# A change to a kernel

A Trainium2 kernel in Tile. Each change is traced through the code before it is run; then its result is given, and at the end why.

## The inputs

From the reference program:

~~~python
D_MODEL = 1024
BATCH = 1
SEQ = 256
DEPTH = 2
HEAD_DIM = 64
GROUP_HEADS = 4
GROUP_WIDTH = GROUP_HEADS * HEAD_DIM
N_GROUPS = 4
D_MIX = N_GROUPS * GROUP_WIDTH
NSA_HEADS = GROUP_HEADS
GDN_HEADS = GROUP_HEADS
MLSTM_HEADS = GROUP_HEADS
CMP_STRIDE = 16
CMP_BLOCK = 2 * CMP_STRIDE
CMP_HIDDEN = 256
SLC_BLOCK = 64
N_SLC = 16
N_LOCAL_SLC = 2
WINDOW = 512
Q_BLOCK = 128
FORCE = 1e6
N_BUCKETS = 32
MAX_DISTANCE = 128
SC_WIDTH = 3
GDN_CONV = 4
GDN_CHUNK = 64
MLSTM_CHUNK = 64
D_FF = 2816
N_SUBLAYERS = 3
EPS = 1e-6
D_IN = sum(s for _, s in IN_LAYOUT)
kernel_name = "hymba_style_nsa_conv_gdn_mlstm_macaron"
~~~

The reference program's inputs, by name, type and shape:

~~~text
x: float32 [1, 256, 1024]
c: float32 [1, 1024]
ada_w: float32 [2, 1024, 9216]
ada_b: float32 [2, 9216]
norm_g: float32 [2, 3, 1024]
ffn1_w13: float32 [2, 1024, 5632]
ffn1_w2: float32 [2, 2816, 1024]
ffn2_w13: float32 [2, 1024, 5632]
ffn2_w2: float32 [2, 2816, 1024]
w_in: float32 [2, 1024, 3484]
b_in: float32 [2, 3484]
q_norm_g: float32 [2, 64]
k_norm_g: float32 [2, 64]
cmp_pos: float32 [2, 32, 64]
cmp_k_w1: float32 [2, 2048, 256]
cmp_k_w2: float32 [2, 256, 64]
cmp_v_w1: float32 [2, 2048, 256]
cmp_v_w2: float32 [2, 256, 64]
t5_table: float32 [32, 4]
sc_conv_w: float32 [2, 3, 256]
gdn_conv_w: float32 [2, 4, 768]
gdn_A_log: float32 [2, 4]
gdn_dt_bias: float32 [2, 4]
gdn_norm_g: float32 [2, 64]
mlstm_f_bias: float32 [2, 4]
mlstm_norm_g: float32 [2, 64]
mix_norm_g: float32 [2, 2, 256]
w_out: float32 [2, 1024, 1024]
~~~

## The kernel

This version passes the check below. Parts that the changes do not touch are left out, as marked.

~~~python
import math
from contextlib import ExitStack
import numpy as np
import concourse.bass as bass
import concourse.tile as tile
from concourse import mybir
from concourse._compat import with_exitstack
F32 = mybir.dt.float32
F32R = mybir.dt.float32r
AF = mybir.ActivationFunctionType
ALU = mybir.AluOpType
I32 = mybir.dt.int32
# ... lines 13 to 15 left out
D = 1024
T = 256
# ... lines 18 to 20 left out
KD = D // 128
# ... lines 22 to 37 left out
FEAT = [("k0", _half("c_k", 0)), ("k1", _half("c_k", 1)), ("q0", _half("c_q", 0)), ("q1", _half("c_q", 1)),
# ... lines 39 to 45 left out
FIDX = {n: i for i, (n, _) in enumerate(FEAT)}
# ... lines 47 to 59 left out
ADA_ORDER = []
# ... lines 61 to 100 left out
def _layout(i):
# ... lines 102 to 105 left out
    a["xT"] = np.ascontiguousarray(f["x"][0].T.reshape(KD, 128, T).transpose(1, 0, 2))
    a["cb"] = np.ascontiguousarray(np.broadcast_to(f["c"].reshape(1, D), (128, D)))
    aw = f["ada_w"].transpose(0, 2, 1).reshape(L, 3, 3, 8, 128, D)
    order = np.array(ADA_ORDER)
    aw = aw[:, order[:, 0], order[:, 1], order[:, 2]]
    a["adaw"] = np.ascontiguousarray(aw)
    for n in ("ffn1", "ffn2"):
        w = np.empty((L, NF, 3, 128, 8, 128), np.float32)
        for l in range(L):
            for h in range(2):
                w[l, :, h] = f[n + "_w13"][l][:, h * FF:(h + 1) * FF].reshape(KD, 128, NF, 128).transpose(2, 1, 0, 3)
            w[l, :, 2] = f[n + "_w2"][l].reshape(NF, 128, 8, 128)
        a[n] = w.reshape(L, NF, 3, 128, 1024)
    wi = f["w_in"].reshape(L, KD, 128, -1).transpose(0, 2, 1, 3)
    a["winf"] = np.stack([wi[:, :, :, c].reshape(L, 128, 1024) for _, c in FEAT], 1)
# ... lines 121 to 131 left out
    for l in range(L):
        put(l, "norm", f["norm_g"][l].reshape(24, 128).T)
        put(l, "ada", f["ada_b"][l].reshape(3, 3, 8, 128)[order[:, 0], order[:, 1], order[:, 2]].T)
        put(l, "bin", np.stack([f["b_in"][l][c] for _, c in FEAT], 1))
# ... lines 136 to 156 left out
def trunk(ctx: ExitStack, tc: tile.TileContext, a: dict, out: bass.AP, dbg=None):
    nc = tc.nc
    sync = nc.sync
    class InOrder:
# ... lines 161 to 164 left out
        def __getattr__(self, name):
            f = getattr(self.engine, name)
            def call(*args, **kw):
                r = f(*args, **kw)
                if self.on and name != "dma_start":
                    if self.last is not None:
                        order(r, self.last)
# ... lines 172 to 175 left out
    const = ctx.enter_context(tc.tile_pool(name="const", bufs=1))
    wk = ctx.enter_context(tc.tile_pool(name="wk", bufs=1))
    pp = ctx.enter_context(tc.tile_pool(name="pp", bufs=1, space=PSUM))
    dp = ctx.enter_context(tc.tile_pool(name="dp", bufs=1, space=DRAM))
    BUFS = {"tc": 8, "tp": 8, "td": 4, "ta": 5, "tk": 2, "ty": 4, "smc": 12, "sma5": 1, "smd": 12, "sma": 10, "raw": 4,
            "wh": 3, "wl": 3, "bg": 3, "bx": 3, "gp": 2, "th": 5}
    PBUFS = {"ab": 2, "c": 3, "y": 3}
    def mm(o, lhsT, rhs, start=True, stop=True):
        return pe.matmul(o, lhsT, rhs, start=start, stop=stop, skip_group_check=True)
    tr = pe.transpose
    def P(name, tag):
        return pp.tile([128, 512], F32, tag=tag, bufs=PBUFS[tag], name=name)
    def TT(name, tag, dtype=F32):
        return wk.tile([128, 512], dtype, tag=tag, bufs=BUFS[tag], name=name)
    def SM(shape, name, tag, dtype=F32):
        return wk.tile(shape, dtype, tag=tag, bufs=BUFS[tag], name=name)
    def BG(name, tag="bg"):
        return wk.tile([128, 1024], F32, tag=tag, bufs=BUFS[tag], name=name)
    def split_into(hi, lo, x, eng=dve):
        act.copy(hi, x)
        eng.tensor_tensor(lo, x, hi.bitcast(F32), op=ALU.subtract)
        return hi, lo
    def split(x, shape, name, tags, eng=dve):
        hi = wk.tile(shape, F32R, tag=tags[0], bufs=BUFS[tags[0]], name=name + "h")
        lo = wk.tile(shape, F32R, tag=tags[1], bufs=BUFS[tags[1]], name=name + "l")
        return split_into(hi, lo, x, eng)
    def split_y(x, name):
        t = wk.tile([128, 2, 512], F32R, tag="ty", bufs=BUFS["ty"], name=name)
        return split_into(t[:, 0], t[:, 1], x)
    unit_no = [0]
    def raw_unit(src, n, name, tag="raw"):
        r = BG(name, tag)[:, :n]
        sync.dma_start(r, src)
        return r
    def unit(src, n, name, wide=False, eng=dve, tag="raw"):
        i = unit_no[0] = unit_no[0] + 1
        r = raw_unit(src, n, name, tag)
        return split(r, [128, n], name, ("bg", "bx") if wide and i % 2 else ("wh", "wl"), eng)
    def mm3(o, a_, b_, ca, cb, start, stop):
        mm(o, a_[0][ca], b_[0][cb], start=start, stop=False)
        mm(o, a_[0][ca], b_[1][cb], start=False, stop=False)
        mm(o, a_[1][ca], b_[0][cb], start=False, stop=stop)
    def ROW(name, dtype=F32):
        return wk.tile([4, T], dtype, tag="th", bufs=BUFS["th"], name=name)
    def F(name, tag):
        return wk.tile([128, T], F32, tag=tag, bufs=BUFS[tag], name=name)
    def order(inst, after):
        tc.add_manual_dep(inst.ins, after.ins.name,
                          mybir.DependencyInfo(mybir.DependencyClass.NoSync, mybir.DependencyReason.DATA),
                          reason="issue order")
    def dump(n, t):
        if dbg is not None and n in dbg:
            sync.dma_start(dbg[n], t)
    xT = const.tile([128, KD, T], F32, name="xT")
    hH = const.tile([128, KD, T], F32R, name="hH")
    hL = const.tile([128, KD, T], F32R, name="hL")
    hT = (hH, hL)
# ... lines 233 to 245 left out
    def load_par(l, after=None):
        PAR[l] = wk.tile([128, NPL - NP0], F32, tag="par", bufs=1, name=f"par{l}")
        if after is not None:
            order(dve.memset(PAR[l][:, 0:1], 0.0), after)
# ... lines 250 to 286 left out
    def ada_load(q, tag):
        if ada_next[0] < 72 * L:
            l, i = divmod(ada_next[0], 72)
            ada_next[0] += 1
            w = BG(f"aw{l}_{i}", tag)
            q.dma_start(w, a["adaw"][l, i])
            ada_ahead.append((w, l, i))
    def ada_use(after=None, each=False):
        if not ada_ahead:
            return
        w, l, i = ada_ahead.pop(0)
        r = dve.scalar_tensor_tensor(w, w, 1.0, cond, op0=ALU.mult, op1=ALU.mult, accum_out=mod[:, l, i:i + 1])
        if after is not None:
            order(r, after)
# ... lines 301 to 311 left out
    def ada_step(n=1, after=None, q=pool, each=False, tag="ty"):
        for _ in range(n):
            ada_load(q, tag)
            ada_use(after, each)
# ... lines 316 to 323 left out
    def late_loads(after):
        load_par(0, after)
        order(dve.memset(cst[:, 128:129], 0.0), after)
# ... lines 327 to 330 left out
        for i in range(2):
            oh.append(TT(f"oh{i}", "tc")[:33])
            order(pool.memset(oh[i][:, 0:1], 0.0), after)
            pool.dma_start(oh[i], a["onehot"][:, 512 * i:512 * i + 512])
    def late_table(after):
        act.copy(cstR, cst[:, 0:384])
        dve.tensor_copy(Vb[:, :, 64], C("blk"))
        for i in range(2):
# ... lines 339 to 341 left out
            act.copy(s[:4], p[:4])
# ... lines 343 to 345 left out
        for g in range(2):
            cf.append(TT(f"cf{g}", "tc")[:15].rearrange("p (h t) -> p h t", h=2))
            pool.dma_start(cf[g], bass.AP(tensor=tab.tensor, offset=tab.offset + 224 + 1024 * g, ap=[[2032, 15], [512, 2], [1, T]]))
            pool.dma_start(BT[:, 2 * g:2 * g + 2], bass.AP(tensor=tabr.tensor, offset=tabr.offset + 127 + 1024 * g, ap=[[2047, 128], [512, 2], [1, T]]))
    def late_bias(after):
# ... lines 351 to 360 left out
    def par_consts(after):
        for l in range(L):
            order(dve.tensor_copy(nA[:, l], PA(l, "alog")), after)
# ... lines 364 to 366 left out
    def rsq(x, name, tag):
        shape = list(x.shape)
        y, t, p = (SM(shape, f"{name}_{c}", tag) for c in "ytp")
# ... lines 370 to 399 left out
    def summed(k):
        pool.tensor_tensor(norm["sq"][0], norm["sq"][0], norm["sq"].pop(k), op=ALU.add)
    hF = []
    def hf32(k):
        return hF[k // 4][:, k % 4]
    def early_activations(l, s):
        hF[:] = [wk.tile([128, 4, T + 1], F32, tag="ty", bufs=BUFS["ty"], name=f"hF{l}{s}{i}") for i in range(2)]
    def scaled(l, s, k):
        act.activation(hf32(k)[:, :T], xT[:, k], AF.Copy, scale=modA[:, l, s, k:k + 1])
    def shifts(l, s, k0=0, k1=KD):
        for k in range(k0, k1, 4):
            n = min(k1, k + 4) - k
            act.copy(hF[k // 4][:, k % 4:k % 4 + n, T:T + 1], modS[:, l, s, k:k + n, None])
    def normed_f(l, k):
        act.activation(hf32(k)[:, :T], hs.pop(k), AF.Identity, bias=modS[:, l, 1, k:k + 1])
    def token_sums(l, s, one=ones[:, 0:1], tag="y"):
        ms = norm["ms"] = P(f"ms{l}{s}", tag)
        sqs = list(norm["sq"].values())
# ... lines 418 to 427 left out
    def token_kept():
        act.copy(rsS, norm["rs"])
    hs = {}
    def normed_x(l, s, k):
        hs[k] = F(f"h{k}", "td")
        r = dve.scalar_tensor_tensor(hs[k], xT[:, k], modA[:, l, s, k:k + 1], rsS, op0=ALU.mult, op1=ALU.mult)
        if "ada" in norm:
            order(r, norm.pop("ada"))
    def normed_hi(l, s, k):
        act.activation(hH[:, k, :T], hs[k], AF.Identity, bias=modS[:, l, s, k:k + 1])
    def normed_lo(l, s, k):
        dve.scalar_tensor_tensor(hL[:, k, :T], hs.pop(k), modS[:, l, s, k:k + 1], hH[:, k, :T].bitcast(F32),
                                 op0=ALU.add, op1=ALU.subtract)
    def normed(l, s):
        for k in range(KD):
# ... lines 443 to 446 left out
        normed_lo(l, s, KD - 2)
        normed_lo(l, s, KD - 1)
    def early_banks():
        return [P(f"e{i}", ("c", "c", "c", "ab", "ab", "y")[i])[:, :T + 1] for i in range(6)]
    def early_step(ps, ws, group, k):
        for i in group:
            mm(ps[i], ws[i][:, 128 * k:128 * k + 128], hf32(k), start=(k == 0), stop=(k == KD - 1))
    def grown(p, l, s, d):
        c = d % 2
        dve.scalar_tensor_tensor(xT[:, d], p[:, c * T:c * T + T], modG[:, l, s, d:d + 1], xT[:, d],
                                 op0=ALU.mult, op1=ALU.add)
    def finish(y, last, l, s, nxt):
        if nxt is not None:
            early_activations(*nxt)
            shifts(*nxt)
        for e in (pe, dve):
            e.switch(True)
        for i in range(4):
            last(i)
        for d in range(KD):
            grown(y[d // 2], l, s, d)
            if nxt is None:
                sync.dma_start(out[:, d], xT[:, d])
            else:
                scaled(*nxt, d)
                square(d)
                if d:
                    summed(d)
    TAIL, AHEAD, PRE = 1, 2, 3
    ROOT, SPREAD = 9, 14
    ALL = slice(None)
    ETAG = {(0, 0): "raw", (0, 1): "raw", (1, 0): "wh", (1, 1): "wl", (2, 0): "bg", (2, 1): "bx"}
    class Half:
# ... lines 480 to 491 stand in the diff
        def high(self, f, i):
            h = self.piece(f, i, 0)
            self.part[f, i] = self.part[f, i], h
            act.copy(h, self.part[f, i][0])
        def low(self, f, i, eng):
            r, h = self.part.pop((f, i))
            o = self.piece(f, i, 1)
            eng.tensor_tensor(o, r, h.bitcast(F32), op=ALU.subtract)
            self.W[f, i] = h, o
        def unit(self, f, parts=range(3), eng=dve, tag="raw"):
            if f < NF:
                for i in parts:
                    self.load(f, i, tag)
                    self.high(f, i)
                    self.low(f, i, eng)
        def early(self, blocks, k):
            if self.e is None:
                self.e = early_banks()
            early_step(self.e, {b: self.W[b // 2, b % 2] for b in blocks}, blocks, k)
        def shift(self, f, h):
            if h == 0:
                self.sh[f] = SM([128, 2], f"sh{f}", "smd")
            dve.tensor_copy(self.sh[f][:, h:h + 1], self.e[2 * f + h][:, T:])
        def rooted(self, f, h):
            if h == 0:
# ... lines 517 to 523 left out
        def gated_hi(self, f):
            self.G[f] = wk.tile([128, 2, T], F32R, tag="tp", bufs=BUFS["tp"], name=f"g{f}")
            act.copy(self.G[f][:, 0], self.sl[f][:, :T])
        def gated_lo(self, f):
            g = self.G[f]
            dve.tensor_tensor(g[:, 1], self.sl.pop(f)[:, :T], g[:, 0].bitcast(F32), op=ALU.subtract)
            self.G[f] = g[:, 0], g[:, 1]
        def up(self, f, p, half, k, start):
            mm3(p[:, half * T:half * T + T], self.W[f, half], hT, (ALL, slice(128 * k, 128 * k + 128)), (ALL, k), start, k == KD - 1)
        def gated(self, f, p):
            sl = self.sl[f] = F(f"sl{f}", "td")
            act.activation(sl, p[:, :T], AF.Silu)
            r = dve.tensor_mul(sl, sl, p[:, T:])
            self.gated_hi(f)
            self.gated_lo(f)
            return r
        def down(self, f, d):
            mm3(self.y[d // 2][:, (d % 2) * T:(d % 2) * T + T], self.W[f, 2], self.G[f], (ALL, slice(128 * d, 128 * d + 128)),
                (ALL, ALL), f == 0 and d % 2 == 0, f == NF - 1)
# ... lines 543 to 546 left out
        def start(self, first):
            l, s = self.l, self.s
            if first:
# ... lines 550 to 556 left out
                for j in range(KD):
# ... lines 558 to 564 left out
                for k in range(KD):
# ... lines 566 to 568 left out
                    if k + 1 < KD:
                        self.rooted_x(k + 1)
                    self.modulated(k)
                    for b in range(2 * PRE + 2):
                        w = self.W[b // 2, b % 2][k // 4]
                        mm(self.e[b // 2][:, (b % 2) * T:(b % 2) * T + T], w[:, 128 * (k % 4):128 * (k % 4) + 128], hf32(k)[:, :T],
                           start=(k == 0 and b % 2 == 0), stop=(k == KD - 1))
                    if k + 1 < KD:
                        ada_use(each=True)
                    dve.tensor_tensor(hL[:, k], hf32(k)[:, :T], hH[:, k].bitcast(F32), op=ALU.subtract)
                self.unit(self.pre, range(2))
            else:
                for k in range(KD):
# ... lines 582 to 594 left out
            for f in range(PRE + 1 if first else 0):
                self.gated(f, self.e[f])
            for f in range(0 if first else PRE):
# ... lines 598 to 605 left out
            for f in range(self.pre + first, self.pre + 2):
# ... lines 607 to 609 left out
        def first_loads(self):
            last = [None]
            def queued(o, i):
                r = sync.dma_start(o, i)
                if last[0] is not None:
                    order(r, last[0])
                last[0] = r
            for f in range(PRE + 1):
                for i in range(2):
                    if f < 2:
                        self.W[f, i] = [TT(f"we{f}_{i}{c}", "tc") for c in range(2)]
                    else:
                        w = BG(f"we{f}_{i}", ("wh", "wl", "bg", "bx")[2 * f + i - 4])
                        self.W[f, i] = [w[:, 0:512], w[:, 512:1024]]
            def weights(c):
                o = 256 * (c % 2)
                for f in range(PRE + 1):
                    for i in range(2):
                        queued(self.W[f, i][c // 2][:, o:o + 256], self.src[self.l, f, i][:, 256 * c:256 * c + 256])
            for j in range(2):
                queued(xT[:, 4 * j:4 * j + 4], a["xT"][:, 4 * j:4 * j + 4])
            for k in range(KD):
                for j in range(2):
                    w = BG(f"aw0_{ada_next[0]}", "raw")
                    queued(w, a["adaw"][0, ada_next[0]])
                    ada_ahead.append((w, 0, ada_next[0]))
                    ada_next[0] += 1
                if k in (0, 1, 3):
                    weights({0: 0, 1: 1, 3: 2}[k])
                if k == 4:
                    weights(3)
        def rooted_x(self, k):
            dve.tensor_mul(hf32(k)[:, :T], xT[:, k], rsS)
        def modulated(self, k):
            l, s = self.l, self.s
            act.activation(hf32(k)[:, :T], hf32(k)[:, :T], AF.Identity, bias=modS[:, l, s, k:k + 1], scale=modA[:, l, s, k:k + 1])
            act.copy(hH[:, k], hf32(k)[:, :T])
        def run(self, n_ada, first=False):
            FT = ("c", "ab", "c", "c") if first else ("c", "c", "ab", "c")
            done = 0
            for f in range(self.pre, NF):
                self.unit(f + AHEAD, range(2))
                self.unit(f + AHEAD, range(2, 3), pool)
                p = P(f"ab{f}", FT[f % 4])
# ... lines 654 to 660 stand in the diff
                    LATE[f](g)
                if f == self.pre:
                    self.y = [P(f"y{i}", "y" if i < 3 else "ab") for i in range(4)]
                while done < max(f - 1 - (f == self.pre), 0) and done < NF - TAIL:
                    for d in range(8):
                        self.down(done, d)
                    done += 1
            while done < NF - TAIL:
                for d in range(8):
                    self.down(done, d)
                done += 1
    def mixer(l, a1, a2):
        held = {}
        def bcol(n):
            i = FIDX[n]
            return PA(l, "bin")[:, i:i + 1]
        def hbcol(n):
# ... lines 678 to 698 stand in the diff
            return act.activation(o, i, AF.Identity, bias=bcol(n))
        def tanh_half(o, i, n):
            return act.activation(o, i, AF.Tanh, bias=hbcol(n), scale=0.5)
        def hf(t, u):
            return t[:, u * T:u * T + T]
        def v2(t):
            return t.rearrange("p (j t) -> p j t", j=2)
        def v4(t):
            return t.rearrange("p (h i) -> p h i", h=4)
        def hr(u):
            return slice(64 * u, 64 * u + 64)
        def v8(t):
            return t.rearrange("p (t h d) -> p t h d", t=2, h=4)
        def turn_back(nt, name, tag):
            p = P(name, tag)
            for t in range(2):
                for j in range(2):
                    tr(p[:, j * T + t * 128:j * T + t * 128 + 128], nt[:, t * T + j * 128:t * T + j * 128 + 128], ident)
            return p
        negb = negR[:, None, :].to_broadcast([128, 4, 128])
        idb = ident[:, None, :].to_broadcast([128, 4, 128])
        def mb(n, w=128):
            return C(n)[:, None, :].to_broadcast([128, 4, w])
        tok = kr = qr = DQ = DK = og = zb = zS = cs = bs = None
        ALL = slice(None)
        Y, wo = {}, {}
        def outp(p, g, d, u, start, stop):
            mm(p[:, (d % 2) * T:(d % 2) * T + T], wo[g][u][:, 128 * d:128 * d + 128], Y[g][:, u * T:u * T + T], start, stop)
            if d == KD - 1:
                used(f"wo{2 * g + u}")
        def placed_on(n, u, o):
            nonlocal tok, kr, qr, DQ, DK, og, zb, zS, cs, bs
            m = n + str(u)
            if n == "k":
                kr = TT("kr", "tp") if u == 0 else kr
                biased(hf(kr, u), o, ("ksw", "kvc")[u])
            elif n == "aq":
                qr = TT("qr", "tp") if u == 0 else qr
                biased(hf(qr, u), o, m)
            elif n == "dq":
                DQ = TT("DQ", "tp") if u == 0 else DQ
                biased(hf(DQ, u), o, m)
            elif n == "dk":
                DK = TT("DK", "tp") if u == 0 else DK
                dve.tensor_scalar(hf(DK, u), o, bcol(m), 0.125, op0=ALU.add, op1=ALU.mult)
            elif n == "o":
                og = TT("og", "tp") if u == 0 else og
                tanh_half(hf(og, u), o, m)
            elif n == "z":
                zb, zS = (TT("zb", "td"), TT("zS", "tp")) if u == 0 else (zb, zS)
                biased(hf(zb, u), o, m)
                tanh_half(hf(zS, u), o, m)
            elif n == "c":
                cs = TT("cs", "tp") if u == 0 else cs
                biased(hf(cs, u), o, m)
            elif n == "x":
                dve.scalar_tensor_tensor(upad[:, u, 2:], o, bcol(m), hf(cs, u), op0=ALU.add, op1=ALU.mult)
            elif n == "b":
                bs = TT("bs", "tp") if u == 0 else bs
                biased(hf(bs, u), o, m)
        def dense(name):
            banks = held["banks"]
            if name[0] == "W":
                g = int(name[1])
                wo[g] = take(f"wo{2 * g}", f"wo{2 * g + 1}")
                if g == WORD[0]:
                    for d in range(8):
                        for u in range(2):
                            outp(po[d // 2], g, d, u, u == 0 and d % 2 == 0, False)
                            yield
                    return
                for i in range(4):
                    p = banks[f"{name}.{i}"] = P(f"pw{g}{i}", "ab")
# ... lines 772 to 780 stand in the diff
                    for t in range(2):
                        banks[f"td{t}"] = P(f"p_td{t}", "ab")
                c = NTA + 256
                for t in range(2):
                    for k in range(2):
                        mm(banks[f"td{t}"][:, :c], hf32(2 * u + k)[:, t * 128:t * 128 + 128], w[:, k * c:k * c + c],
                           start=(u == 0 and k == 0), stop=(u == 3 and k == 1))
                        if t and k:
                            used(name)
                        yield
                return
            if u == 0:
                banks[n] = P("hid" if n == "h" else f"p_{name}", "ab")
            p = banks[n]
            if n == "h":
                s, q = divmod(u, 4)
# ... lines 797 to 808 stand in the diff
        held["banks"], going = {}, {}
        def step(name, n=1):
            if name not in going:
                going[name] = dense(name)
            for _ in range(n):
                next(going[name], None)
        def token_major(t):
            nonlocal tok
            if tok is None:
                tok = wk.tile([128, 2, NTA], F32, tag="tok", name="tok")
            dve.tensor_add(tok[:, t], held["banks"][f"td{t}"][:, :NTA], PA(l, "tokb"))
        def token_major_v(t):
            dve.tensor_add(dvaug[:, t, :, 0:64], held["banks"][f"td{t}"][:, NTA:NTA + 256].rearrange("p (h d) -> p h d", h=4),
                           PA(l, "dvb").rearrange("p (h d) -> p h d", h=4))
        def placed_on_all(n):
            p = held["banks"].pop(n)
            if n[0] == "W":
                i = int(n[-1])
                grown(p, l, 1, 2 * i)
                grown(p, l, 1, 2 * i + 1)
            elif n == "h":
                held["hidS"] = wk.tile([128, 512], F32, tag="hid", bufs=1, name="hidS")
                act.copy(held["hidS"], p)
            else:
                for u in range(2):
                    placed_on(n, u, hf(p, u))
        for i, n in enumerate(("gn", "mn")):
            dve.tensor_scalar(hgn[:, l, i:i + 1], PA(l, n), 0.5, None, op0=ALU.mult)
# ... lines 837 to 843 stand in the diff
            n = ("k0", "k1", "q0", "q1", "v0", "v1")[j]
            if j % 2 == 0:
                cvs[n[0]] = TT("cv" + n[0], "tc")
            o = hf(cvs[n[0]], j % 2)
            sh = held["sh" + n] = SM([128, 1], "sh" + n, "smd")
            dve.tensor_mul(o, pe6[j][:, :T], rsS)
            dve.tensor_add(sh, pe6[j][:, T:], bcol(n))
        def padded(n, u):
            conv_in(n, u, held[f"sh{n}{u}"], hf(cvs[n], u))
        sil, cvs = {}, {}
        KQ = BG("KQ").rearrange("p (j c t) -> p j c t", j=2, c=2)
        def conv_in(n, u, bias, src):
            if u == 0:
                held["gp" + n] = wk.tile([128, 2, 3 + T], F32, tag="gp", bufs=BUFS["gp"], name="gp" + n)
                pool.memset(held["gp" + n][:, :, 0:3], 0.0)
            act.activation(held["gp" + n][:, u, 3:], src, AF.Identity, bias=bias)
        def taps(n, u):
            j = 2 * "kqv".index(n) + u
            gp, o = held["gp" + n], hf(cvs[n], u)
            w = PA(l, "gconv")[:, 4 * j:4 * j + 4]
            dve.tensor_scalar(o, gp[:, u, 0:T], w[:, 0:1], None, op0=ALU.mult)
            for i in range(1, 4):
                dve.scalar_tensor_tensor(o, gp[:, u, i:i + T], w[:, i:i + 1], o, op0=ALU.mult, op1=ALU.add)
        def tanh_of(n):
            sil[n] = v2(TT("silv", "tc")) if n == "v" else KQ[:, :, "kq".index(n), :]
            act.activation(sil[n], v2(cvs[n]), AF.Tanh, scale=0.5)
        def silu(n):
            dve.scalar_tensor_tensor(sil[n], sil[n], 1.0, v2(cvs[n]), op0=ALU.add, op1=ALU.mult)
        AP0 = [BG(f"AP0{q}", "bx").rearrange("p (u c i) -> p u c i", u=2, c=2) for q in range(2)]
        AP1 = BG("AP1", "bx").rearrange("p (h c i) -> p h c i", h=4, c=2)
# ... lines 874 to 891 left out
        W0 = v4(BG("W0"))
        W1 = v4(TT("W1", "td"))
        As, Ti, Tt, Qs = [None, None], [None, None], [None, None], [None, None]
        def four(name, lhs, rhs, plus=False):
            p = P(name, "c")
            for h in range(4):
                s = slice(h * 128, h * 128 + 128)
# ... lines 899 to 930 left out
        def inv_u(t):
            p_at[t] = P(f"at{t}", "c")
# ... lines 933 to 935 left out
        def inv_w(t):
            if level[t] == 128:
                Tt[t] = TT(f"Tt{t}", "tc")
                act.copy(Tt[t], p_at[t])
            else:
                Tt[t] = wk.tile([128, 2, 3 + T], F32, tag="gp", bufs=BUFS["gp"], name=f"Tt{t}")[:, 0, :T]
                act.copy(Tt[t], p_at[t][:, :T])
# ... lines 943 to 950 left out
        def inv_n(t):
            Tn[t] = TT(f"T{t}", "tc")
            act.copy(ordered(Tn[t], level[t], 1), halves(Ti[t][:, T:], level[t]))
# ... lines 954 to 985 left out
        def biases(b, t, u):
            n = 128 * (t + 1)
            if u == 0:
                E = v4(TT(f"E{b}{t}", "ta")) if t == 0 else v4(BG(f"E{b}{t}", "raw"))
# ... lines 990 to 1006 left out
        def kept(b, t, s):
            pt = Pts[b, t, s] = TT(f"pt{b}{t}{s}", "ta")
            act.copy(pt, held["et", b, t, s])
# ... lines 1010 to 1016 left out
        def early(group, k):
            early_step(pe6, W6, group, k)
            if k == KD - 1:
# ... lines 1020 to 1025 left out
        a1.last(0)
        a1.last(1)
        shifts(l, 1)
        grown(a1.y[0], l, 0, 0)
        scaled(l, 1, 0)
        grown(a1.y[0], l, 0, 1)
        a1.last(2)
        a1.last(3)
        grown(a1.y[1], l, 0, 2)
        square(0)
        grown(a1.y[1], l, 0, 3)
        square(1)
        grown(a1.y[2], l, 0, 4)
# ... lines 1039 to 1046 left out
        grown(a1.y[2], l, 0, 5)
        square(5)
        grown(a1.y[3], l, 0, 6)
# ... lines 1050 to 1055 left out
        grown(a1.y[3], l, 0, 7)
# ... lines 1057 to 1095 left out
        undone(2)
        normed_x(l, 1, 3)
        normed_x(l, 1, 1)
        normed_f(l, 1)
        undone(3)
        normed_f(l, 3)
        normed_x(l, 1, 2)
        normed_f(l, 4)
        normed_x(l, 1, 5)
        normed_f(l, 2)
        normed_f(l, 5)
        normed_x(l, 1, 6)
        normed_f(l, 6)
        normed_x(l, 1, 7)
        normed_f(l, 7)
        step("aq0", 2)
        undone(4)
        step("aq0", 2)
        step("aq0", 4)
        step("aq1", 2)
        padded("q", 0)
        undone(0)
        undone(5)
        step("aq1", 5)
        padded("q", 1)
        taps("q", 1)
# ... lines 1122 to 1128 stand in the diff
        ada_use()
        ada_load(sync, "raw")
# ... lines 1131 to 1136 stand in the diff
        step("td3", 4)
        ada_use()
        ada_load(sync, "raw")
        token_major(0)
        token_major_v(0)
        token_major(1)
        step("ksw")
        z8 = SM([128, 2, 8], "z8", "smc")
        dve.tensor_add(z8, tok[:, :, 0:8], PA(l, "dtf")[:, None, :].to_broadcast([128, 2, 8]))
        dve.tensor_scalar(z8[:, :, 4:8], z8[:, :, 4:8], -1.0, None, op0=ALU.mult)
        ex = SM([128, 2, 24], "ex", "smc")
        dve.scalar_tensor_tensor(ex[:, :, 0:8], z8, -1.0, z8, op0=ALU.mult, op1=ALU.min)
        dve.tensor_scalar(ex[:, :, 8:24], tok[:, :, 8:24], -1.0, 60.0, op0=ALU.mult, op1=ALU.min)
        token_major_v(1)
        step("ksw", 7)
# ... lines 1152 to 1157 stand in the diff
        ada_use()
        ada_load(sync, "raw")
        act.activation(ex, ex, AF.Exp)
        step("kvc")
        lt = SM([128, 2, 8], "lt", "smc")
        dve.tensor_scalar(lt, ex[:, :, 0:8], 2.0, None, op0=ALU.add)
        dve.reciprocal(lt, lt)
        dve.tensor_mul(lt, ex[:, :, 0:8], lt)
        lq = SM([128, 2, 8], "lq", "smc")
        dve.tensor_mul(lq, lt, lt)
        lp = SM([128, 2, 8], "lp", "smc")
        dve.tensor_scalar(lp, lq, ATANH[-1], None, op0=ALU.mult)
        for n in ATANH[-2::-1]:
            dve.scalar_tensor_tensor(lp, lp, n, lq, op0=ALU.add, op1=ALU.mult)
        dve.scalar_tensor_tensor(lp, lp, 1.0, lt, op0=ALU.add, op1=ALU.mult)
        sp = SM([128, 2, 8], "sp", "smc")
        dve.tensor_scalar(sp, z8, 0.0, None, op0=ALU.max)
        dve.scalar_tensor_tensor(sp, lp, 2.0, sp, op0=ALU.mult, op1=ALU.add)
        gl = SM([128, 2, 4], "gl", "smc")
        dve.tensor_mul(gl, sp[:, :, 0:4], nA[:, l, None, :].to_broadcast([128, 2, 4]))
        glh = SM([128, 2, 4], "glh", "smc", F32R)
        gll = SM([128, 2, 4], "gll", "smc", F32R)
        padded("k", 1)
        step("kvc")
        step("dq0", 2)
        step("dq0", 5)
        ada_use()
        ada_load(sync, "raw")
# ... lines 1186 to 1190 left out
        act.copy(glh, gl)
# ... lines 1192 to 1200 left out
        ada_load(sync, "raw")
# ... lines 1202 to 1206 left out
        dve.tensor_tensor(na, bb, tok[:, :, 24:28], op=ALU.subtract)
        dve.tensor_tensor(aa, tok[:, :, 24:28], bb, op=ALU.subtract)
# ... lines 1209 to 1216 left out
        dve.tensor_tensor(gll, gl, glh.bitcast(F32), op=ALU.subtract)
# ... lines 1218 to 1228 left out
        def decays(t):
            for g in (glh, gll):
                ugt = TT(f"ug{t}", "tc", F32R)
                pool.tensor_tensor(v4(ugt), utb, g[:, t, :, None].bitcast(F32).to_broadcast([128, 4, 128]), op=ALU.mult)
                ug[t].append(ugt)
# ... lines 1234 to 1236 left out
        ada_load(sync, "raw")
# ... lines 1238 to 1256 left out
        seg0 = BG("seg0").rearrange("p (h i) -> p h i", h=4)
# ... lines 1258 to 1270 left out
        placed_on_all("dq")
# ... lines 1272 to 1288 left out
        ada_load(sync, "raw")
# ... lines 1290 to 1305 left out
        MV = wk.tile([128, 2, 16, 32], F32, tag="ty", bufs=BUFS["ty"], name="MV")
        pool.memset(MV[:, :, :, 16:], 0.0)
        for s in range(2):
            for u in range(2):
                src = kr[64 * s:64 * s + 64, T:T + 256].rearrange("p (n c) -> p n c", c=16)
                for q in range(2):
                    dve.tensor_copy(MV[64 * u:64 * u + 64, s, 8 * q:8 * q + 8, 0:15],
                                    src[:, q:q + 15, u::2].rearrange("p n c -> p c n"))
# ... lines 1314 to 1322 left out
        ada_load(sync, "raw")
        act.copy(nMs[0], negM)
        step("c1", 3)
        kr_()
        for b in range(2):
            act.copy(KB[hr(1 - b), b], KB[hr(b), b])
# ... lines 1329 to 1341 left out
        ada_load(sync, "raw")
# ... lines 1343 to 1346 left out
        ada_load(sync, "raw")
# ... lines 1348 to 1363 left out
        ada_load(sync, "raw")
        step("h0")
        biases(0, 1, 1)
        dve.tensor_tensor(nMs[1], negM, nMs[0].bitcast(F32), op=ALU.subtract)
# ... lines 1368 to 1375 left out
        mm(p_mw2, identR, negb, start=False)
# ... lines 1377 to 1390 left out
        dve.tensor_tensor(em, p_nm[:, 0:8].rearrange("p (t h) -> p t h", t=2), bb, op=ALU.subtract)
# ... lines 1392 to 1400 left out
        ada_load(sync, "raw")
# ... lines 1402 to 1433 left out
        def taps_b(u):
            w = PA(l, "sconv")[:, 3 * u:3 * u + 3]
            o = hf(cs, u)
# ... lines 1437 to 1442 left out
        ada_load(sync, "raw")
# ... lines 1444 to 1459 left out
        ada_load(sync, "raw")
# ... lines 1461 to 1471 left out
        placed_on_all("dk")
# ... lines 1473 to 1491 left out
        ada_load(sync, "raw")
# ... lines 1493 to 1516 left out
        ada_load(sync, "raw")
# ... lines 1518 to 1546 left out
        ada_load(sync, "raw")
# ... lines 1548 to 1553 left out
        yB = wk.tile([128, 512], F32, tag="ty", bufs=BUFS["ty"], name="yB")
        for u in range(2):
            dve.scalar_tensor_tensor(hf(yB, u), hf(cs, u), PA(l, "mixb")[:, u:u + 1], p_rb, op0=ALU.mult, op1=ALU.mult)
# ... lines 1557 to 1596 left out
        ada_load(sync, "raw")
# ... lines 1598 to 1632 left out
        ada_load(sync, "raw")
# ... lines 1634 to 1664 left out
        inv_r(0)
        step("W1")
        inv_w(0)
        inv_t(0)
        inv_n(1)
        inv_v(1)
        placed_on_all("o")
        kc = SM([128, 15], "kc", "sma")
        dve.tensor_copy(kc, p_kc[:, 0:15])
        ks = SM([128, 15], "ks", "sma")
        dve.tensor_mul(ks, kc, kc)
        dve.tensor_tensor(Vb[:, :, 0:64], p_kc[:, None, 64:128].to_broadcast([128, 4, 64]),
                          C("blk")[:, :, None].to_broadcast([128, 4, 64]), op=ALU.mult)
        p_mc = P("msc", "y")
        mm(p_mc[:15, 0:1], ks[0:64], ones[0:64, 0:1])
        turned(0, 0, 0)
        inv_q(1)
        xk = SM([15, 1], "xk", "sma")
        dve.tensor_scalar(xk, p_mc[:15, 0:1], 1.0 / 64, EPS, op0=ALU.mult, op1=ALU.add)
        rk = rsq(xk, "rk", "sma")
        step("W1")
        ada_use()
        dve.tensor_scalar(og, og, 1.0, hgn[:, l, 1:2], op0=ALU.add, op1=ALU.mult)
        inv_a(1)
        step("W1", 2)
        inv_v(0)
# ... lines 1691 to 1698 stand in the diff
        inv_r(1)
        step("W1")
        p_rc = P("rkc", "y")
        mm(p_rc[:, 0:15], rk.to_broadcast([15, 128]), ident[:15, 0:15])
        inv_u(1)
        for u in range(2):
            dve.scalar_tensor_tensor(kcb[hr(u), 15 * u:15 * u + 15], kc[hr(u)], gk[hr(u), l:l + 1], p_rc[hr(u), 0:15],
                                     op0=ALU.mult, op1=ALU.mult)
        step("z0", 2)
        inv_r(0)
        step("z0")
        inv_w(1)
        inv_t(1)
        step("z0", 2)
        ada_use()
        kept(0, 0, 0)
        inv_w(0)
        p_nd = turn_back(nd, "nDt", "y")
        step("z0")
        yD = wk.tile([128, 512], F32, tag="ty", bufs=BUFS["ty"], name="yD")
        dve.tensor_mul(yD, og, p_nd)
        dump("yD", yD)
        p_sc = P("sc", "y")
        for t in range(2):
            for q in range(2):
                c = 60 * t + 30 * q
# ... lines 1725 to 1734 left out
        dve.tensor_tensor(sc, sc, mx[:, :, :, None].to_broadcast([128, 2, 4, 15]), op=ALU.subtract)
# ... lines 1736 to 1761 left out
        act.copy(pcs, p_ec[:, :T])
# ... lines 1763 to 1767 left out
        act.copy(U[:, 0], p_u1[:, :T].rearrange("p (h d) -> p h d", h=4))
# ... lines 1769 to 1788 left out
        dve.tensor_tensor(vp[:, 1], vp[:, 1], p_r2[:, :T].rearrange("p (h d) -> p h d", h=4), op=ALU.subtract)
        gather(1, 0, held["pc", 1])
        yA = wk.tile([128, 512], F32, tag="ty", bufs=BUFS["ty"], name="yA")
# ... lines 1792 to 1799 left out
        act.copy(U[:, 1], p_u2[:, :T].rearrange("p (h d) -> p h d", h=4))
# ... lines 1801 to 1822 left out
        sqo = TT("sqo", "tc")
        act.activation(sqo, oC, AF.Square)
        xo = SM([128, 2, 4], "xo", "smc")
        dve.tensor_reduce(xo, v8(sqo), AX.X, ALU.add)
        dve.scalar_tensor_tensor(xo, xo, 1.0 / 64, xq2, op0=ALU.mult, op1=ALU.add)
        ro = rsq(xo, "ro", "smc")
        no = TT("no", "tc")
        dve.tensor_tensor(v8(no), v8(oC), ro[:, :, :, None].to_broadcast([128, 2, 4, 64]), op=ALU.mult)
        placed(1)
        dump("yA", yA)
        step("W3", 4)
        turned_y(0)
        p_oc = turn_back(no, "oCt", "c")
        placed(0)
        Y[0] = yA
        dve.scalar_tensor_tensor(zS, zS, 1.0, zb, op0=ALU.add, op1=ALU.mult)
        placed_on_all("W3.2")
        po = [P(f"po{i}", "y" if i < 3 else "ab") for i in range(4)]
        step("W0")
        yC = wk.tile([128, 512], F32, tag="ty", bufs=BUFS["ty"], name="yC")
        dve.scalar_tensor_tensor(yC, zS, hgn[:, l, 0:1], p_oc, op0=ALU.mult, op1=ALU.mult)
        dump("yC", yC)
        Y[2] = yC
        step("W0", 3)
        step("W0", 11)
        step("W0")
# ... lines 1849 to 1855 stand in the diff
                    outp(po[i], WORD[1], d, u, False, u == 1)
        early_activations(l, 2)
        last(0)
        shifts(l, 2)
        for d in range(KD):
            if d % 2 == 0 and d < 6:
                last(d // 2 + 1)
            grown(po[d // 2], l, 1, d)
            scaled(l, 2, d)
            square(d)
            if d:
                summed(d)
        for f, i in ((3, 0), (3, 1), (4, 0), (0, 2)):
            a2.load(f, i)
        for k in range(3):
            a2.early(range(4), k)
        token_sums(l, 2)
        token_root()
        a2.early(range(4), 3)
        for k in range(4):
            a2.early((4, 5), k)
            if k == 1:
                token_spread(l, 2)
                token_kept()
        for k in range(4, KD):
            a2.early(range(6), k)
        for k in range(KD):
# ... lines 1883 to 1886 left out
            if k in (1, 3):
                a2.high(3, k // 2)
        normed_lo(l, 2, KD - 1)
        a2.low(3, 0, dve)
        a2.low(3, 1, dve)
        a2.high(0, 2)
        a2.low(0, 2, pool)
        a2.load(4, 1)
        a2.load(1, 2)
        for f in range(PRE):
            a2.shift(f, 0)
            a2.rooted(f, 0)
            a2.shift(f, 1)
            a2.rooted(f, 1)
            a2.silu(f)
            if f:
                a2.gate(f - 1)
                a2.gated_hi(f - 1)
            if f == 1:
                a2.high(4, 0)
                a2.low(4, 0, pool)
            if f == 2:
                a2.gated_lo(0)
        a2.gate(2)
        a2.gated_hi(2)
        a2.gated_lo(1)
        a2.gated_lo(2)
        a2.high(4, 1)
        a2.low(4, 1, dve)
        a2.high(1, 2)
        a2.low(1, 2, pool)
        pe.switch(False)
        dve.switch(False)
        act.switch(False)
        pool.switch(False)
        for f in range(2, PRE + 2):
            a2.unit(f, range(2, 3))
# ... lines 1924 to 1933 stand in the diff
        a2.run(28 if l == 0 else 8)
        finish(a2.y, a2.last, l, 2, (1, 0) if l == 0 else None)
def kernel(**inputs):
    import concourse.bacc as _bacc
    from concourse.bass_utils import run_bass_kernel_spmd as _run
    host = _layout(inputs)
    nc = _bacc.Bacc("TRN2", target_bir_lowering=False, num_devices=1)
    arrays, aps = {}, {}
    for name, arr in host.items():
        arrays[f"in_{name}_dram"] = arr
        aps[name] = nc.dram_tensor(f"in_{name}_dram", arr.shape, mybir.dt.from_np(arr.dtype), kind="ExternalInput").ap()
    out = nc.dram_tensor("out_0_dram", (128, KD, T), F32, kind="ExternalOutput").ap()
    with tile.TileContext(nc) as tc:
        trunk(tc, aps, out)
    r = _run(nc, [arrays], core_ids=[0])
    got = np.asarray(r.results[0]["out_0_dram"])
    return np.ascontiguousarray(got.transpose(1, 0, 2).reshape(D, T).T.reshape(1, T, D))
~~~

## The check

Each version is built for the chip and then run in the instruction-level simulator with its race detector on. The run must end, and the outputs must be finite and agree with the reference within bounds. A version can fail by a data race, a semaphore race, a deadlock, NaN or inf, wrong values, a read of memory that it has not written, or a refusal by the build. The simulator fills memory that was never written with NaN and refuses most reads of bytes that still belong to an earlier tile. Tile gives a tile its slot at its first write; tiles of one tag take their slots in the order in which the code first writes them, while other ready work may be reordered; a deadlock over slots is found when the kernel is built.

## Change 1, to the kernel above

~~~diff
--- before.py
+++ after.py
@@ -480,12 +480,17 @@
         def __init__(self, l, s, src):
             self.l, self.s, self.src = l, s, src
             self.W, self.G, self.sl, self.sh, self.part = {}, {}, {}, {}, {}
-            self.e = None
+            self.e, self.at = None, {}
             self.pre = PRE + (l == 0 and s == 0)
         def load(self, f, i, tag="raw"):
             self.part[f, i] = raw_unit(self.src[self.l, f, i], 1024, f"w{f}_{i}", tag)
-        def whole(self, f, i, tag):
-            self.W[f, i] = raw_unit(self.src[self.l, f, i], 1024, f"we{f}_{i}", tag)
+        def whole(self, f, i, tag, here=False, after=None):
+            w = self.W[f, i] = BG(f"we{f}_{i}", tag)
+            if here or after is not None:
+                r = dve.memset(w[:, 0:1], 0.0)
+                if after is not None:
+                    order(r, after)
+            sync.dma_start(w, self.src[self.l, f, i])
         def piece(self, f, i, j):
             t = ("bg", "bx") if (f + i) % 2 else ("wh", "wl")
             return wk.tile([128, 1024], F32R, tag=t[j], bufs=BUFS[t[j]], name=f"w{f}_{i}" + "hl"[j])
@@ -654,7 +659,7 @@
                 for half in range(2):
                     for k in range(KD):
                         self.up(f, p, half, k, start=(k == 0))
-                g = self.gated(f, p)
+                g = self.at[f] = self.gated(f, p)
                 i, m = f - self.pre - 1, NF - 5 - self.pre
                 ada_step(n_ada * (i + 1) // m - n_ada * i // m if 0 <= i < m else 0, g, sync if first else pool)
                 if first and f in LATE:
@@ -678,21 +683,51 @@
             i = FIDX[n]
             return hb[:, l, i:i + 1]
         WORD = (0, 2)
-        ready, live = {}, {}
         units = ["k0", "k1", "q0", "q1", "v0", "v1", "aq0", "aq1", "td0", "td1", "td2", "td3", "ksw", "kvc", "dq0", "dq1",
                  "b0", "b1", "c0", "c1", "x0", "x1", "h0", "h1", "dk0", "dk1", "h2", "h3", "h4", "o0", "h5", "h6", "h7", "o1",
                  "wo2", "wo3", "z0", "z1", "wo6", "wo7", "wo0", "wo1", "wo4", "wo5"]
+        split_units = [n for n in units if n[:-1] in ("dq", "b", "c", "x", "dk", "o", "z")]
+        ready, live, firsts = {}, {}, {}
+        CAP = {"raw": 4, "wh": 3, "wl": 3, "bg": 1, "bx": 1}
+        def free(tag):
+            return CAP[tag] - list(live.values()).count(tag)
         def load(tag):
             n = units.pop(0)
             i, d = n[:-1], n[-1]
             src, w = {"td": ("wtd", 2 * (NTA + 256)), "h": ("cw1", 1024), "wo": ("wout", 1024)}.get(i, ("winf", 1024))
-            ready[n] = raw_unit(a[src][l, FIDX[n] if src == "winf" else int(d)], w, "w" + n, tag)
+            src = a[src][l, FIDX[n] if src == "winf" else int(d)]
+            ready[n] = raw_unit(src, w, "w" + n, tag)
             live[n] = tag
         def used(n):
-            tag = live.pop(n)
-            if units and not (tag in ("bg", "bx") or list(live.values()).count(tag) >= CAP[tag]):
-                load(tag)
-        CAP = {"raw": 4, "wh": 3, "wl": 3}
+            if n in firsts:
+                live.pop(n + "h")
+                live.pop(n + "l")
+                firsts.pop(n)
+            else:
+                live.pop(n)
+            more()
+        def space():
+            return sum(max(free(t), 0) for t in ("wl", "wh", "raw"))
+        def slot():
+            return next(t for t in ("wl", "raw", "wh") if free(t) > 0)
+        def more():
+            while units and space() > (2 if split_units and len(firsts) < 2 else 0):
+                load(slot())
+        def ahead():
+            if split_units and split_units[0] in ready and len(firsts) < 2 and space() > 1:
+                n = split_units.pop(0)
+                r, both = ready[n], []
+                for c in "hl":
+                    tag = live[n + c] = slot()
+                    both.append(wk.tile([128, 1024], F32R, tag=tag, bufs=BUFS[tag], name=f"w{n}{c}"))
+                firsts[n] = ready[n] = both
+                act.copy(both[0], r)
+                pool.tensor_tensor(both[1], r, both[0].bitcast(F32), op=ALU.subtract)
+                live.pop(n)
+                more()
+        def both(k):
+            act.copy(hH[:, k], hf32(k)[:, :T])
+            dve.tensor_tensor(hL[:, k], hf32(k)[:, :T], hH[:, k].bitcast(F32), op=ALU.subtract)
         def take(*names):
             return [ready.pop(n) for n in names]
         def biased(o, i, n):
@@ -772,9 +807,13 @@
                     for d in (2 * i, 2 * i + 1):
                         for u in range(2):
                             outp(p, g, d, u, u == 0, u == 1)
+                            if u and d in (2, 6):
+                                ahead()
                             yield
                 return
             w, = take(name)
+            if name in split_units:
+                split_units.remove(name)
             n, u = {"ksw": ("k", 0), "kvc": ("k", 1)}.get(name) or (name[:-1], int(name[-1]))
             if n == "td":
                 if u == 0:
@@ -797,12 +836,19 @@
                 for c in range(4):
                     mm(p[32 * c:32 * c + 32, T * s:T * s + T], held["MV"][:, s, 4 * q + c], w[:, c * 256:c * 256 + 256],
                        start=(u == 0), stop=(q == 3))
+                    if c == 1:
+                        ahead()
                     if c == 3:
                         used(name)
                     yield
             else:
                 for k in range(KD):
-                    mm(hf(p, u), w[:, 128 * k:128 * k + 128], hf32(k)[:, :T], start=(k == 0), stop=(k == KD - 1))
+                    if isinstance(w, list):
+                        mm3(hf(p, u), w, hT, (ALL, slice(128 * k, 128 * k + 128)), (ALL, k), k == 0, k == KD - 1)
+                    else:
+                        mm(hf(p, u), w[:, 128 * k:128 * k + 128], hf32(k)[:, :T], start=(k == 0), stop=(k == KD - 1))
+                    if k == 2:
+                        ahead()
                     if k == KD - 1:
                         used(name)
                     yield
@@ -837,7 +883,7 @@
         early_activations(l, 1)
         for tag in ("raw", "raw", "raw", "raw", "wh", "wl", "wh", "wl", "bg", "bx", "wh", "wl"):
             load(tag)
-        CAP["raw"] = 0
+        CAP["raw"] = 1
         pe6, W6 = early_banks(), {}
         z = po = None
         def undone(j):
@@ -1122,7 +1168,6 @@
         step("aq1")
         placed_on_all("aq")
         ada_load(sync, "raw")
-        ada_load(sync, "raw")
         step("td0", 4)
         undone(1)
         step("td1")
@@ -1131,6 +1176,8 @@
         taps("q", 0)
         padded("k", 0)
         step("td1", 3)
+        for k in range(4):
+            both(k)
         step("td2")
         step("td2")
         step("td2", 2)
@@ -1152,6 +1199,8 @@
         ada_use()
         ada_load(sync, "raw")
         tanh_of("q")
+        for k in range(4, KD):
+            both(k)
         step("kvc", 2)
         taps("k", 0)
         step("kvc", 4)
@@ -1691,8 +1740,8 @@
         placed_on_all("W1.2")
         step("W1")
         attended(1, 1)
-        a2.whole(0, 0, "bg")
-        a2.whole(0, 1, "bg")
+        a2.whole(0, 0, "bg", True)
+        a2.whole(0, 1, "bg", True)
         inv_u(0)
         inv_a(0)
         inv_q(0)
@@ -1849,7 +1898,7 @@
         placed_on_all("W3.3")
         wo[WORD[1]] = take(f"wo{2 * WORD[1]}", f"wo{2 * WORD[1] + 1}")
         for f, i, t in ((1, 0, "wh"), (1, 1, "bx"), (2, 0, "bx"), (2, 1, "wl")):
-            a2.whole(f, i, t)
+            a2.whole(f, i, t, True)
         def last(i):
             for d in (2 * i, 2 * i + 1):
                 for u in range(2):
@@ -1924,10 +1973,11 @@
     for l in range(L):
         if l:
             load_par(l)
-        a1, a2 = Half(l, 0, a["ffn1"]), Half(l, 2, a["ffn2"])
+        a1 = Half(l, 0, a["ffn1"])
         if l:
             for (f, i), t in ETAG.items():
-                a1.whole(f, i, t)
+                a1.whole(f, i, t, after=a2.at[8])
+        a2 = Half(l, 2, a["ffn2"])
         a1.start(l == 0)
         a1.run(28 if l == 0 else 20, first=(l == 0))
         mixer(l, a1, a2)
~~~

### Trace

1. Hunks in order.
- `Half.__init__` gains `at`; `whole` may put a DVE memset of column 0 before its DMA.
- `run` stores `self.at[f]`.
- The mixer's weight loader gets new `CAP`, `free`, `slot`, `more`, `ahead`, and `both(k)`, which writes hH and hL.
- `dense` calls `ahead()` and uses `mm3` for split units.
- `CAP["raw"]` goes from 0 to 1.
- One `ada_load(sync, "raw")` disappears before `step("td0", 4)`.
- `both(0..3)` follows td1; `both(4..7)` follows `tanh_of("q")`.
- `a2.whole` passes `True` on bg, wh, bx and wl.
- The outer loop creates `a2` later and passes `after=a2.at[8]`.

2. Name check. At l=1, `a2.at[8]` is read before `a2` is rebound, so it is layer 0's ffn2. Its `run` covers f = 3..21 (NF = 22), so key 8 exists. At l=0 the `if l:` skips it. In `ahead`, `both` is a local list and hides nothing it needs. The memset and the DMA write the same tile, so Tile orders them.

3. Does the loader ever ask for an absent unit? The initial loads leave raw k0 k1 q0 q1; wh v0 aq0 td2; wl v1 aq1 td3; bg td0; bx td1. Once the six early units are used, free slots are wl 1, raw 1, wh 1. Space is 3 > 2, so ksw goes to wl. When aq0 is used, kvc goes to raw; aq1 brings dq0 to wl; td2 brings dq1 to wh; td3 brings b0 to wl. Every next unit is resident before its `take`.

4. First split: in `ksw`, k = 2, `split_units[0]` is dq0, it is in `ready`, and space is 2 (wh). Pieces h and l both take wh beside dq1, three of three. `live.pop("dq0")` frees wl; `more` sees space 1 and loads nothing. On use, `firsts` holds dq0 and both piece keys are popped. With two splits resident the threshold is 0, so the remaining three slots keep filling. In the tail, W1 holds wo2 and wo3, z0 and z1 hold four at most, wo6 the seventh; later uses bring wo7, wo0, wo1, wo4, wo5. The counts close.

5. Who writes hH and hL before `mm3` on dq0? `both(k)` for 0..3 comes after td1, for 4..7 before the last kvc steps, and `step("dq0", 2)` comes later. `normed_f` has written all eight `hf32(k)` before either. The matmul takes F32R [128,128] and F32R [128,256] and writes one half bank. For u = 1, `start` clears only bits in the bank, as the Trainium skill's PSUM page says, so the finished u = 0 data stays. Pool's subtraction reads and writes SBUF only. Closed.

6. Can the DVE memset in `whole` deadlock on a slot? For wh and wl at the end of the mixer only wo4 and wo5 are live, so each three-slot tag has one free. For bx, the AP0 and AP1 users are earlier in code as far as printed. For bg, KQ, seg0 and W0 are the tenants, and the lines that use W0 and seg0 are left out, so this stays undecided. At l=1 the memset is traced after `finish`, and every earlier holder precedes it in code.

7. Raw slots: one weight, the ada tiles, and E01, E11. The removed load lowers the ada lead by one, which makes room for the weight. The space side is consistent. But what does the removed load do to the total of ada tiles? It needs 72 per layer, 144 in all, since `ada_load` stops only at `72 * L`.

8. Count by hand. `first_loads` takes 2 x 8 = 16. `a1.run(28)` telescopes `n_ada*(i+1)//m` to 28, making 44. Printed mixer `ada_load(sync, "raw")` lines before the change: two before td0, one after td1, one after `td3`, one in the hunk with `tanh_of("q")`, one before `act.activation(ex...)`, one after `step("dq0", 5)`, then original lines 1201, 1237, 1289, 1323, 1342, 1347, 1364, 1401, 1443, 1460, 1492, 1517, 1547, 1597, 1633: 7 + 15 = 22.
 Before: 44 + 22 = 66, `a2.run(28)` gives 94, layer 1's `a1.run(20)` gives 114, mixer 136, `a2.run(8)` gives 144. That is exactly 144, and 136 = 72 + 64 is exactly the scale and shift entries of sublayer 2 if each sublayer has 24 with its gate last. The exact fit says no further load hides in the left-out lines.

9. After the change, the mixer loads 21. Layer 0: 65 at mixer end, still at least 64; 93 after ffn2, needing 88. Layer 1: 113 after ffn1 (41 of layer 1, needing 40); 134 at mixer end, which is 62 of layer 1 where 64 are needed; then 142 at the end.

10. Is the shortfall harmless? `ada_use` returns silently on an empty `ada_ahead`, so nothing raises. `mod[:, 1, 62:64]` is written only during `a2.run`, after the layer 1 sublayer 2 modulation is read by `normed_x`, `normed_hi` and the early path. `mod[:, 1, 70:72]` is never written, while `grown` in layer 1's last `finish` reads `modG` for all eight d. The lines deriving modA, modS and modG, and ADA_ORDER itself, are left out; under any order all 72 entries of a layer feed something, and two are never produced. `mod` or its derived columns stay NaN-filled, and `grown` adds p * NaN to xT, which is stored to `out`. No later line fills them.

11. Weighing: the bg slot question of step 6 is only possible, its lines being unprinted. The missing ada entries happen on every schedule if no hidden load exists, and the exact 144 supports that. They surface as NaN from never-written columns reaching the layer 1 activations and the output, rather than as a read of another tile's bytes. The forecast is a NaN failure, with a never-written read as the neighbouring label.

Verdict before the run: it produces NaN or inf (chance of passing: 21 in 100).

### Result

The version read memory that it had not written, or went out of bounds.

~~~text
RuntimeError: Attempt to read data for sbuf tensor modS_88 (id: 23) accessed memory that's uninitialized
~~~

## Trying a fix

Steps 9 and 10 found it: the uninitialized `modS_88` (id 23) fits layer 1 owning 62 modulation entries where `shifts(l, 2)` likely needs 64. Two must be supplied beforehand; `a1.run` does so without taking back the `raw` slot, as restoring the deleted load would.

~~~diff
--- before.py
+++ after.py
@@ -1980,5 +1980,5 @@
         a2 = Half(l, 2, a["ffn2"])
         a1.start(l == 0)
-        a1.run(28 if l == 0 else 20, first=(l == 0))
+        a1.run(28 if l == 0 else 22, first=(l == 0))
         mixer(l, a1, a2)
         a2.run(28 if l == 0 else 8)
~~~

The running total over both layers is now 93 + 22 = 115 entries after layer 1's ffn1, 136 after its mixer and 144 at the end. With m = 14, the quota stays at two loads per pass at most, as 28 gives elsewhere, and uses `ty`, not `raw`. Layer 0 keeps 65 against 64. The build already found no slot deadlock. The remaining risk is a fault late in layer 1, or left-out lines that depend on when entries arrive. Chance of passing: 86 in 100.

The patched version passed the check.

The run confirms that two more loads in layer 1's `a1.run` close the fault and that the new loader stands; the patched version was not run on a chip. It cures the fault and gives up no part of the change. Layer 0 keeps its one-load shortfall and its unchanged need of 64, which rests on left-out lines. "as 28 gives elsewhere" holds for `a2.run(28)`; layer 0's `a1.run`, with m = 13, sometimes loads three.

## Why change 1 failed

The deciding rule comes from the code and the message: every column must be loaded and reduced before its derived column is read. `ada_use` returns silently when `ada_ahead` is empty, so a lost load raises nothing by itself. Before the change the printed counts gave 136 loads by the end of layer 1's mixer and 144 in all, so both totals were met and the total alone was not what protected the earlier reads. The message names `modS` but neither the layer nor the reading line; that the fault lies in layer 1 is shown by the patch, which changes only layer 1's count. A chip would be harmed: the code would use unwritten bytes as a shift, giving wrong values.

The trace in hindsight. The cause was right, but the predicted symptom was not. Steps 8 and 9 decided it; 22, 144, 134, 62 and 142 recount correctly.

Step 10, "stay NaN-filled, and `grown` adds p * NaN to xT", and step 11, "They surface as NaN", are false as the first event: the simulator refused the read of `modS_88`. Step 11 kept the never-written read that occurred only as "the neighbouring label".

The 24-per-sublayer order in step 8, and so the needs of 40, 64 and 88 in step 9, rested on left-out lines, as did the derivation in step 10. The patched version, which keeps the new loader, `both` and the memsets, settles the doubts of steps 3 to 7 for the simulator only.

To carry over. When an edit removes one call from a hand-spread sequence of loads whose consumer returns silently on an empty list, total the calls over all layers and at each point where their results are first read.
